# A change to a kernel

A Trainium2 kernel in Tile. Each change is traced through the code before it is run; then its result is given, and at the end why.

## The inputs

From the reference program:

~~~python
D_MODEL = 1024
BATCH = 1
SEQ = 512
DEPTH = 2
RW_HEADS = 8
RW_HEAD = 64
RW_DIM = RW_HEADS * RW_HEAD
RW_LORA_W = 64
RW_LORA_A = 64
RW_LORA_G = 128
RW_SPLITS = [RW_DIM, 2 * RW_DIM, 3 * RW_DIM, 3 * RW_DIM + RW_LORA_W,
             3 * RW_DIM + RW_LORA_W + RW_LORA_A]
SG_GROUPS = 4
SG_CHUNK = 128
SG_GROUP_DIM = 128
SG_DIM = SG_GROUPS * SG_GROUP_DIM
AB_SHIFT_DIM = 3 * RW_DIM + RW_LORA_W + RW_LORA_A + RW_LORA_G
AB_IN_DIM = AB_SHIFT_DIM + 2 * SG_DIM
AB_MIX_DIM = RW_DIM + SG_DIM
MLA_HEADS = 16
MLA_Q_RANK = 256
MLA_KV_RANK = 256
MLA_NOPE = 64
MLA_ROPE = 32
MLA_V = 64
MLA_QK = MLA_NOPE + MLA_ROPE
MLA_IN_DIM = MLA_Q_RANK + MLA_KV_RANK + MLA_ROPE
MLA_MIX_DIM = MLA_HEADS * MLA_V
ROPE_THETA = 10000.0
Q_BLOCK = 128
MEM_LEN = 256
XA_HEADS = 4
XA_HEAD = D_MODEL // XA_HEADS
MOE_GROUPS = 4
MOE_PER_GROUP = 8
MOE_EXPERTS = MOE_GROUPS * MOE_PER_GROUP
MOE_TOPK = 2
MOE_FF = 512
MOE_BLOCK = 128
DN_ALPHA = (2 * DEPTH) ** 0.25
LN_EPS = 1e-5
RMS_EPS = 1e-6
~~~

The reference program's inputs, by name, type and shape:

~~~text
x: float32 [1, 512, 1024]
mem: float32 [1, 256, 1024]
ab_w_in: float32 [1, 1024, 2816]
ab_mu: float32 [1, 1792]
rw_w0: float32 [1, 512]
rw_w2: float32 [1, 64, 512]
rw_a0: float32 [1, 512]
rw_a2: float32 [1, 64, 512]
rw_g2: float32 [1, 128, 512]
rw_k_k: float32 [1, 512]
rw_k_a: float32 [1, 512]
rw_r_k: float32 [1, 8, 64]
rw_gn_g: float32 [1, 512]
rw_gn_b: float32 [1, 512]
sg_ln_g: float32 [1, 4, 128]
sg_ln_b: float32 [1, 4, 128]
sg_ws: float32 [1, 4, 128, 128]
sg_b: float32 [1, 4, 128]
ab_w_out: float32 [1, 1024, 1024]
mla_w_in: float32 [1, 1024, 544]
mla_q_norm: float32 [1, 256]
mla_kv_norm: float32 [1, 256]
mla_wq_b: float32 [1, 256, 1536]
mla_wkv_b: float32 [1, 256, 2048]
mla_w_out: float32 [1, 1024, 1024]
ln1_g: float32 [2, 1024]
ln1_b: float32 [2, 1024]
xa_wq: float32 [2, 1024, 1024]
xa_wkv: float32 [2, 1024, 2048]
xa_wo: float32 [2, 1024, 1024]
ln2_g: float32 [2, 1024]
ln2_b: float32 [2, 1024]
moe_w_group: float32 [2, 1024, 4]
moe_b_group: float32 [2, 4]
moe_w_expert: float32 [2, 1024, 32]
moe_b_expert: float32 [2, 32]
moe_w_gate: float32 [2, 32, 1024, 512]
moe_w_up: float32 [2, 32, 1024, 512]
moe_w_down: float32 [2, 32, 512, 1024]
ln3_g: float32 [2, 1024]
ln3_b: float32 [2, 1024]
~~~

## The kernel

This version passes the check below. Parts that the changes do not touch are left out, as marked.

~~~python
import math
from contextlib import ExitStack, contextmanager
from itertools import islice
import numpy as np
import concourse.bass as bass
import concourse.tile as tile
from concourse import mybir
from concourse.bass import IndirectOffsetOnAxis
F32 = mybir.dt.float32
F32R = mybir.dt.float32r
BF16 = mybir.dt.bfloat16
I32 = mybir.dt.int32
# ... lines 13 to 16 left out
DRAM = bass.MemoryType.DRAM
P = 128
T = 512
NT = T // P
D = 1024
KD = D // P
NE = 32
FF = 512
# ... lines 25 to 32 stand in the diff
    def __init__(self, nc, tc, A, out):
        self.nc, self.tc, self.A, self.out = nc, tc, A, out
        self.rings, self.nsplit = [], 4
        self.lo_eng = nc.vector
        self.keys, self.vals = {}, {}
        self.kept = None
    @contextmanager
    def psums(self, name, **tags):
        with self.tc.tile_pool(name="ps_" + name, bufs=1, space=PSUM, reuse_waits="tile") as ps:
            self.ps, self.pst = ps, tags
            yield
    def keep_psums(self, name, **tags):
        self.kept = ExitStack()
        self.kept.enter_context(self.psums(name, **tags))
    def psum(self, tag, name="ps"):
        return self.ps.tile([P, 512], F32, name=name, tag=tag, bufs=self.pst[tag])
    def pool(self, st, name, side="right"):
        with self.tc.high_priority():
            return st.enter_context(self.tc.tile_pool(name=name, bufs=1, side=side, reuse_waits="tile"))
    def ring(self, st, name, n, at=0):
# ... lines 53 to 57 left out
    def wtile(self, name="wc", dt=F32):
        p, tag, n = r = self.rings.pop(0)
        if n:
            self.rings.append(r)
        return p.tile([P, 2048], dt, name=name, tag=tag, bufs=n or 1)
# ... lines 63 to 66 left out
    def low(self):
        if isinstance(self.lo_eng, list):
            self.lo_eng.append(self.lo_eng.pop(0))
            return self.lo_eng[-1]
        return self.lo_eng
    def wchunk(self, src, shape, name="wc"):
        t = self.wtile(name)
# ... lines 74 to 81 left out
    def gain(self, pool, n, l, tiles=(None, None)):
        return [self.bcast(pool, self.A[f"{n}_{x}"][l], D, f"ln{x}", t=t) for x, t in zip("gb", tiles)]
# ... lines 84 to 89 left out
    def rsqrt(self, *args, **kw):
        return run(self.rsqrt_steps(*args, **kw))
    def rsqrt_steps(self, pool, v, n, eps, name, scale=1.0, op1=ALU.add):
        V = self.nc.vector
# ... lines 94 to 96 left out
        V.tensor_scalar(x, v, scale, eps, op0=ALU.mult, op1=op1)
        yield
        yi = y.bitcast(I32)
        V.tensor_scalar(yi, x.bitcast(I32), 1, None, op0=ALU.logical_shift_right)
# ... lines 101 to 119 left out
        V = self.nc.vector
# ... lines 121 to 126 left out
    def layer_norm(self, *args, **kw):
        run(self.layer_norm_steps(*args, **kw))
    def layer_norm_steps(self, t, scale, g, b, share=256, src=None):
        V, S_, G_ = self.nc.vector, self.nc.scalar, self.nc.gpsimd
        m, r, nm = scale
        c = D - share
        w = slice(c, D)
# ... lines 134 to 136 left out
        parts = [slice(j, min(j + 512, c)) for j in range(0, c, 512)]
        for j, s in enumerate(parts):
            x = src[j][:, :s.stop - s.start] if src else t[:, s]
            V.scalar_tensor_tensor(t[:, s], x, m, g[:, s], op0=ALU.subtract, op1=ALU.mult)
# ... lines 141 to 145 left out
    def tile(self, *args, **kw):
        return self.pool.tile(*args, **kw)
def interleave(*gens):
    gens = [g if isinstance(g, tuple) else (g, 1) for g in gens]
    while gens:
        left = []
        for g, n in gens:
            try:
                for _ in range(n):
                    next(g)
# ... lines 156 to 163 left out
def split(k, hi, lo, src, eng=None):
    k.nc.scalar.copy(hi, src)
    (eng or k.low()).tensor_tensor(lo, src, hi.bitcast(F32), op=ALU.subtract)
def wsplit(k, sp, src, a, n=1024):
    if k.nsplit == 0:
        t = k.wtile("ws", F32R)
        hv, lv = (x.rearrange("p (a b) -> p a b", a=a) for x in (t[:, :n], t[:, n:2 * n]))
# ... lines 171 to 174 left out
    hv = hi[:, :n].rearrange("p (a b) -> p a b", a=a)
# ... lines 176 to 213 left out
def proj_tm(k, sp, w, c0, xh, xl, ntok, tag, consume, by_token=False, order=(0, 1), fine=False):
    nc = k.nc
    pieces, ps = [], {}
    def mm(i, c, wh, wl):
        if i not in ps:
            ps[i] = k.psum(tag, name="ptm")
        for kk in range(2):
            kc = c * 2 + kk
            s = slice(i * P, (i + 1) * P)
            (lh, ll), j = (xh[kc // 4], kc % 4) if isinstance(xh, list) else ((xh, xl), kc)
            mm3(nc, ps[i], lh[:, j, s], ll[:, j, s], wh[:, kk, :], wl[:, kk, :], kc == order[0] * 4, kc == order[1] * 4 + 3)
    for half in order:
        raw = k.wchunk(w[half * 512:(half + 1) * 512, c0:c0 + 512].rearrange("(k p) n -> p k n", p=P),
                       (4, 512), name="wt")
        for q in range(2):
            wh, wl = wsplit(k, sp, raw[:, q * 2:q * 2 + 2, :], 2)
            if by_token:
                pieces.append((half * 2 + q, wh, wl))
# ... lines 232 to 243 left out
def run(gen):
    while True:
        try:
            next(gen)
        except StopIteration as e:
            return e.value
def end_with(k, op, mem, n, stack):
    for i in range(n):
        if i == n - 4:
            k.lo_eng = k.nc.gpsimd
            next(mem)
            k.lo_eng = k.nc.vector
        if i == n - 1:
            k.lo_eng = k.nc.gpsimd
            next(mem)
            k.lo_eng = k.nc.vector
        next(op)
    run(op)
    stack.close()
    k.lo_eng = [k.nc.gpsimd, k.nc.vector]
    run(mem)
    k.lo_eng = k.nc.vector
def out_proj(k, pool, sp, w, yh, yl, gb, tags="ab", order=(0, 1), route=False, fine=False):
    nc = k.nc
    V = nc.vector
    st = [k.ln_stats(pool, i) for i in range(NT)]
    for half in range(2):
        s = slice(half * 512, (half + 1) * 512)
        def consume(i, ps):
            V.scalar_tensor_tensor(k.h[:, i, s], k.h[:, i, s], ALPHA, ps, op0=ALU.mult, op1=ALU.add)
            V.bn_stats(st[i][:, half], k.h[:, i, s])
            if half == 1:
                scale = k.ln_scale(pool, st[i], f"ln_{i}")
                if route:
                    k.router.step(i, scale, *gb)
# ... lines 279 to 281 left out
def memory_keys(k, l, pool, place, mh, ml, tag):
    nc = k.nc
    k.keys[l] = k.dram.tile([P, 4, 1024], F32, name=f"keys{l}")
    t = {}
    def store(h):
        nc.scalar.dma_start(k.keys[l][:, h], t.pop(h).bitcast(F32))
    def consume(b, ps):
        h, kk = divmod(b, 2)
        if kk == 0:
            if h:
                store(h - 1)
            t[h] = place(h)
        v = t[h].rearrange("p (j k n) -> p j k n", j=2, k=2)
        split(k, v[:, 0, kk], v[:, 1, kk], ps[:, :256], nc.vector)
        if b == KD - 1:
            store(h)
    return proj_cm(k, pool, k.A["xa_wkv"][l], 0, D, mh, ml, 256, tag, consume)
def memory_kv(k, l, place, sp, tag):
    nc, A = k.nc, k.A
    mh, ml = (place(n).rearrange("p (k n) -> p k n", k=KD) for n in ("mh", "ml"))
    load_split(k, A["memT"], mh, ml, KD, 256)
    yield
    if l not in k.keys:
        yield from memory_keys(k, l, sp, lambda h: place("keys", h), mh, ml, tag)
    k.vals[l] = k.dram.tile([P, 4, 2, 2, 256], F32, name=f"vals{l}")
    done = []
    def store():
        while done:
            h, i, v = done.pop(0)
            for j in range(2):
                nc.sync.dma_start(k.vals[l][:, h:h + 2, j, i], v[j].bitcast(F32).rearrange("p (h d) -> p h d", h=2))
    for half in range(2):
        def consume(i, ps):
            if half == 1 or i == 0:
                store()
            v = [place(n) for n in ("vh", "vl")]
            split(k, *v, ps, nc.vector)
            done.append((2 * half, i, v))
        yield from proj_tm(k, sp, A["xa_wkv"][l], D + half * 512, mh, ml, 2, tag, consume)
# ... lines 321 to 328 stand in the diff
    for b, _ in enumerate(memory_keys(k, l, None, lambda h: p.tile([P, D], F32R, name=f"kTe{h}", tag=f"last{h % 2}", bufs=1), mh, ml, tag)):
        if b == 3:
            k.lo_eng = k.nc.vector
    k.lo_eng, k.nsplit = k.nc.vector, 4
def cross_attention(k, l, rs):
    nc, tc, A, c = k.nc, k.tc, k.A, k.cst
    V = nc.vector
    M = 256
    NH, HD = 4, 256
    scale = HD ** -0.5
    with ExitStack() as st:
        if k.kept is None:
            k.keep_psums(f"xa{l}", a=4, b=4)
        st.push(k.kept)
        k.kept = None
# ... lines 344 to 346 left out
        if l not in k.vals:
            n = {"mh": 2048, "ml": 2048, "keys": 1024, "vh": 512, "vl": 512}
            run(memory_kv(k, l, lambda what, h=0: base.tile([P, n[what]], F32R, name="m" + what, bufs=1), base, "a"))
        kv = {}
        def load(h):
            kv[h] = [kvp.tile([P, 2, 2, 256], F32R, name=n, tag=n, bufs=2) for n in ("kT", "vm")]
            nc.gpsimd.dma_start(kv[h][0].rearrange("p j k n -> p (j k n)"), k.keys[l][:, h])
            nc.gpsimd.dma_start(kv[h][1], k.vals[l][:, h])
        load(0), load(1)
        with ExitStack() as s2:
# ... lines 357 to 361 left out
            gb = [base.tile([P, D], F32, name=n) for n in ("lng", "lnb")]
# ... lines 363 to 365 left out
            def consume(b, ps):
# ... lines 367 to 370 left out
                V.scalar_tensor_tensor(lo, ps, -scale, hi.bitcast(F32), op0=ALU.mult, op1=ALU.subtract)
            qgen = proj_cm(k, base, A["xa_wq"][l], 0, D, hh, hl, T, "a", consume)
            def scores(h, i2):
# ... lines 374 to 380 left out
                V.tensor_reduce(mx, ps.rearrange("p (j m) -> p j m", j=2), axis=AX.X, op=ALU.min)
# ... lines 382 to 387 left out
            def values(h):
# ... lines 389 to 399 left out
                for m in range(2):
                    t = [pool.tile([P, T], F32R, name=f"pT{m}", tag=n, bufs=2) for n in ("ph", "pl")]
                    split(k, *t, pp[m], V)
                    pT.append(t)
                return pT
            def heads_out(h, pT):
                for d in range(2):
                    po = k.psum("a" if h + 1 < NH else "b", name="po")
                    for m in range(2):
                        v = [kv[h][1][:, j, m, d * P:(d + 1) * P] for j in range(2)]
                        mm3(nc, po, *v, *pT[m], m == 0, m == 1)
                    split(k, oh[:, 2 * h + d], ol[:, 2 * h + d], po)
            ln = []
            op = out_proj(k, base, base, A["xa_wo"][l], oh, ol, ln, route=rs is not None)
            k.nsplit = 0
            next(qgen), next(qgen)
            k.nsplit = 4
            ln += k.gain(base, "ln2", l, gb)
            for h in range(NH):
                scores(h, 0), scores(h, 1)
                fill = qgen if h + 1 < NH else op
                next(fill)
                pT = values(h)
                next(fill)
# ... lines 424 to 426 left out
            run(qgen)
        sk.close()
        if rs is not None:
            k.ring(rs, f"ringC{l}", 4)
            k.router = Router(k, rs, k.pool(st, f"xa{l}r"), l, "a")
        run(op)
        if rs is not None:
            k.router.finish()
class Router:
    def __init__(self, k, rs, tmp, l, tag):
# ... lines 437 to 448 stand in the diff
        for j, n in enumerate(("ln2_g", "ln2_b")):
            nc.sync.dma_start(self.gb[j * KD:(j + 1) * KD, :], A[n][l].rearrange("(k p) -> k p", p=P))
        self.rb = k.bcast(tmp, A["moe_rb"][l], 36, "rb")
        self.ln = {}
        for n in range(EARLY):
            k.ring(rs, f"ring{l}{n}", 1, at=len(k.rings))
    def copy(self, i):
        return self.p.tile([P, KD, P], F32, name=f"hT{i}", tag=f"last{i % 2}", bufs=1)
    def weights(self):
        k, nc, V = self.k, self.k.nc, self.k.nc.vector
        pt = k.psum(self.tag, name="pgb")
        nc.tensor.transpose(pt[:, :2 * KD], self.gb, k.cst["ident"][:2 * KD, :2 * KD])
        col = self.tmp.tile([P, 2 * KD], F32, name="gbcol")
        V.tensor_copy(col, pt[:, :2 * KD])
        w = self.w2
        for j in range(2):
            V.tensor_tensor(w[:, :, j * 36:j * 36 + 36], self.wr, col[:, j * KD:(j + 1) * KD, None].to_broadcast([P, KD, 36]), op=ALU.mult)
        ps = k.psum(self.tag, name="pwgb")
        for kk in range(KD):
            nc.tensor.matmul(ps[:, :72], k.cst["one"], w[:, kk, :], start=(kk == 0), stop=(kk == KD - 1))
        self.sg = self.tmp.tile([P, 36], F32, name="sg")
        V.tensor_copy(self.sg, ps[:, :36])
        self.sb = self.tmp.tile([P, 36], F32, name="sb")
        V.tensor_tensor(self.sb, ps[:, 36:72], self.rb, op=ALU.add)
        self.wg = self.tmp.tile([P, KD, 36], F32, name="wg")
        nc.gpsimd.tensor_copy(self.wg, w[:, :, :36])
    def turn(self, i):
        k, nc = self.k, self.k.nc
        hT = self.hT[i] = self.hT[i] if i in self.hT else self.copy(i)
        for q in range(2):
            pt = k.psum(self.tag, name="ptr")
            for j in range(4):
                kk = q * 4 + j
                nc.tensor.transpose(pt[:, j * P:(j + 1) * P], k.h[:, i, kk * P:(kk + 1) * P], k.cst["ident"])
            nc.scalar.copy(hT[:, q * 4:q * 4 + 4, :], pt.rearrange("p (a b) -> p a b", a=4))
# ... lines 484 to 496 stand in the diff
        hT = self.hT.pop(i)
        for kk in range(KD):
            nc.tensor.matmul(pl[:, :36], hT[:, kk, :], self.wg[:, kk, :], start=(kk == 0), stop=(kk == KD - 1))
        (m, r, nm), g, b = self.ln[i]
        V.scalar_tensor_tensor(self.L[:, i], pl[:, :36], r, self.sb, op0=ALU.mult, op1=ALU.add)
        V.scalar_tensor_tensor(self.L[:, i], self.sg, nm, self.L[:, i], op0=ALU.mult, op1=ALU.add)
    def accumulate(self, i):
        self.k.nc.scalar.activation(self.k.h[:, i], self.k.h[:, i], AF.Copy, scale=ALPHA)
    def step(self, i, scale, g, b):
        self.ln[i] = (scale, g, b)
        if i == 0:
            self.weights()
            return
        self.turn(i - 1)
# ... lines 511 to 524 stand in the diff
    for name, v in parts:
        a = np.asarray(v).reshape(-1, P).T
        CV[name] = off
        off += a.shape[1]
        cols.append(a)
    return np.ascontiguousarray(np.concatenate(cols, 1))
for _n, _o in (("mu", 0), ("w0", 14), ("a0", 18), ("k_k", 22), ("k_a", 26), ("r_k", 30)):
    CV[_n] = _o
NCV = 34
def mix_constants():
# ... lines 535 to 540 left out
    first = [np.tile((np.arange(T) % P != 0), (P, 1)), sel8.reshape(P, -1), p[:, None] <= p[None, :],
# ... lines 542 to 544 left out
    return [np.concatenate([np.asarray(a, np.float32) for a in x], 1) for x in (first, loop)]
MIXA, MIXB = mix_constants()
DECAY = math.exp(-0.5)
def mixer(k):
    nc, tc, A, c = k.nc, k.tc, k.A, k.cst
    V, S_, G_, E = nc.vector, nc.scalar, nc.gpsimd, nc.tensor
# ... lines 551 to 553 left out
    with ExitStack() as st:
# ... lines 555 to 557 left out
        KR = rw.tile([P, 4, 2, T], F32, name="KR")
# ... lines 559 to 567 left out
        def col(name, i):
            return cv[:, CV[name] + i:CV[name] + i + 1]
        with ExitStack() as s1:
            s1.enter_context(k.psums("mix", a=4, b=4))
            pool = k.pool(s1, "mx1")
# ... lines 573 to 581 left out
            def tmp(name):
                return pool.tile([P, T], F32, name=name, tag="tmp", bufs=5)
            def shifted(dst, ps, i):
                S_.activation(dst, ps, AF.Copy, scale=omu[:, i:i + 1])
                V.scalar_tensor_tensor(dst[:, 1:], ps[:, 0:T - 1], col("mu", i), dst[:, 1:], op0=ALU.mult, op1=ALU.add)
# ... lines 587 to 589 left out
            def gates():
                for p in range(4):
                    for t, nm, r in ((vv[:, p], "w0", slice(0, 64)), (Bn[:, p], "a0", slice(64, 128))):
                        ps = k.psum("a", name="plora")
                        E.matmul(ps, wa2[r, p * P:(p + 1) * P], wa[r, :], start=True, stop=True)
                        last = S_.activation(t, ps, AF.Sigmoid, bias=col(nm, p))
                return last
            def decay(p):
                sg = vv[:, p]
                cs, wm1 = tmp("cs"), tmp("wm1")
# ... lines 600 to 602 left out
                V.tensor_tensor(c3, c3, WM[:, p, :, None].to_broadcast([P, NT, P]), op=ALU.subtract)
                V.tensor_tensor(wm1, cs, sg, op=ALU.subtract)
# ... lines 605 to 609 left out
            def take_k(p, ps):
                shifted(Kh[:, p], ps, 4 + p)
                sq = tmp("sq")
                S_.activation(sq, Kh[:, p], AF.Square, scale=col("k_k", p))
# ... lines 614 to 616 left out
            def load():
# ... lines 618 to 620 left out
                for kk in range(KD):
                    split(k, xh[:, kk, :], xl[:, kk, :], raw[:, kk, :])
                V.tensor_scalar(omu, cv[:, CV["mu"]:CV["mu"] + 14], -1.0, 1.0, op0=ALU.mult, op1=ALU.add)
                V.tensor_scalar(oka, cv[:, CV["k_a"]:CV["k_a"] + 4], -1.0, 1.0, op0=ALU.mult, op1=ALU.add)
            run(proj_cm(k, pool, w_in, 1536, P, xh, xl, T, "b", lora, load=load))
# ... lines 626 to 630 left out
            next(kgen)
            last = gates()
# ... lines 633 to 635 left out
            for p in range(4):
                if p:
                    next(kgen)
                with tc.issue_after(last.ins):
                    decay(p)
            run(kgen)
# ... lines 642 to 796 left out
            pr, fl = prep(), filler()
# ... lines 798 to 809 left out
        with ExitStack() as s2:
# ... lines 811 to 820 left out
            def tl(shape, name, bufs=1, p=pool):
                return p.tile([P] + shape, F32, name=name, tag=name, bufs=bufs)
            def chunk(q):
                return slice(q * P, (q + 1) * P)
            def front(q):
                qs = chunk(q)
                F, VT = tl([8, 512], "F", 2), tl([512], "VT", 2)
                X0, X = tl([8, 128], "X0"), tl([8, 128], "X", 2)
# ... lines 829 to 867 left out
            def back(q):
                qs = chunk(q)
                F, VT, X, bv = st_[q]
# ... lines 871 to 915 left out
            def tail(q):
# ... lines 917 to 935 left out
                pg = k.psum("b", name="pg")
# ... lines 937 to 960 left out
            def place(n, h=0):
                if n == "keys":
                    if not keys:
                        keys.append(rw.tile([P, 4096], F32R, name="mkeys", tag="KR", bufs=1))
# ... lines 965 to 989 left out
def mla(k):
    nc, tc, A, c = k.nc, k.tc, k.A, k.cst
    V = nc.vector
    NH = 16
    with ExitStack() as st:
        k.keep_psums("mla", a=4, b=4)
        pool = k.pool(st, "mla")
        rt = pool.tile([P, ROPE.shape[1]], F32, name="rope")
# ... lines 998 to 1080 left out
        for j in range(2):
            pr = k.psum("b", name="prow")
# ... lines 1083 to 1102 left out
        def group(hg):
# ... lines 1104 to 1107 left out
            for i in range(NT):
                ps = k.psum("a", name="pv")
                s = slice(i * P, (i + 1) * P)
# ... lines 1111 to 1115 left out
        def prep(h):
# ... lines 1117 to 1122 left out
            if h % 2 == 0:
                kh, kl = kvp[hg]
                w = slice((g // 2) * P, (g // 2 + 1) * P)
# ... lines 1126 to 1128 left out
                for par, rows in ((0, slice(0, 64)), (1, slice(64, 128))):
                    V.tensor_tensor(kE[par][m % NB][rows, :], ps[rows, :], rrow[rows, :], op=ALU.mult)
            qh, ql = qp[h // 4]
            w = slice((h % 4) * P, (h % 4 + 1) * P)
# ... lines 1133 to 1138 left out
        def scores(h, i):
# ... lines 1140 to 1145 left out
            V.tensor_reduce(mx, ps[:, :n], axis=AX.X, op=ALU.min)
# ... lines 1147 to 1155 left out
        def turn(h, i):
            n = (i + 1) * P
            pe, sm = pes.pop((h, i))
            if i == 0:
                pTs[h] = p2.tile([P, NT, T], F32, name="pT", tag="pT", bufs=2)
            pt = k.psum("b", name="ppt")
            for b in range(i + 1):
                nc.tensor.transpose(pt[:, b * P:(b + 1) * P], pe[:, b * P:(b + 1) * P], c["ident"])
            nc.scalar.copy(pTs[h][:, 0:i + 1, i * P:(i + 1) * P], pt[:, :n].rearrange("p (a b) -> p a b", b=P))
        def values(h):
            hg, g = divmod(h, 8)
            j, m = h % 2, h // 2
            if j == 0:
                pos[m] = k.psum("a", name="po")
            po, pT = pos[m], pTs.pop(h)
            for b in range(NT):
                nc.tensor.matmul(po[j * 64:(j + 1) * 64, b * P:], vt[hg][:, b, g * 64:(g + 1) * 64], pT[:, b, b * P:],
                                 start=(b == 0), stop=(b == NT - 1))
            if j == 1:
                split(k, oh[:, m, :], ol[:, m, :], pos.pop(m))
        units = [(h, i) for h in range(NH) for i in range(NT)]
        prep(0)
        for n in range(len(units) + 5):
# ... lines 1179 to 1185 left out
            if 3 <= n < len(units) + 3:
                turn(*units[n - 3])
# ... lines 1188 to 1193 left out
        mem = memory_kv(k, 1, lambda what, h=0: mm[:, int(what == "ml")] if what in ("mh", "ml")
# ... lines 1195 to 1210 left out
ROPE = rope_tables()
# ... lines 1212 to 1218 left out
    out[:, 0::2] = np.concatenate([nope, pe, sw], -1)[:, 0::2]
    out[:, 1::2] = np.concatenate([pe, sw, nope], -1)[:, 1::2]
    return out.reshape(256, 2048)
class WorkTiles:
    PLACES = {"wy": ("yh0", "yh1", "yl0", "yl1"), "wc": ("C",)}
    def __init__(self, k, pool):
# ... lines 1225 to 1231 stand in the diff
                if name in names:
                    t = self.pool.tile([P, 2048], dt, name=place, tag=place, bufs=1)
                    self.views.update((x, t[:, j * 512:(j + 1) * 512]) for j, x in enumerate(names))
                    return self.views[name]
            self.views[name] = self.pool.tile([P, n], dt, name=name, tag=name, bufs=1)
        return self.views[name]
# ... lines 1238 to 1250 left out
class ExpertWeights:
    def __init__(self, k, l):
        self.k, self.l = k, l
        todo = [(2 * pr + j, what, half) for pr in range(NE // 2) for what in "gud" for half in range(2) for j in range(2)]
        n = len(k.rings)
        self.todo = iter(todo[:7] + todo[8:10] + todo[12:n] + todo[7:8] + todo[10:12] + todo[n:])
        self.ready, self.order, self.last = {}, [], []
        for _ in range(n):
            self.load()
    def load(self):
        k, A, l = self.k, self.k.A, self.l
        key = e, what, half = next(self.todo)
        self.order.append(key)
        name = f"w{what}{l}_{e}_{half}"
        if what == "d":
            src = A["moe_w_down"][l, e].rearrange("(p k) d -> p k d", p=P)[:, half * 2:half * 2 + 2]
            if e < NE - 2 or half == 0:
                self.ready[key] = k.wchunk(src, (2, D), name=name)
                return
            self.ready[key] = k.wtile(name).rearrange("p (a b) -> p a b", a=2)
            self.last.append((self.ready[key], src))
            if len(self.last) == 2:
                for kk in range(2):
                    for t, x in self.last:
                        k.nc.sync.dma_start(t[:, kk], x[:, kk])
        else:
            w = A["moe_w_gate"] if what == "g" else A["moe_w_up"]
            src = w[l, e].rearrange("(p k) f -> p k f", p=P)[:, half * 4:half * 4 + 4]
            self.ready[key] = k.wchunk(src, (4, FF), name=name)
    def take(self, *key):
        if key not in self.ready:
            self.load()
        return self.ready.pop(key)
    def load_until_spare(self):
        rings, size = self.k.rings, len(self.k.rings)
        used = [j for j in range(size) if self.order[j - size] not in self.ready]
        for _ in range(max(j for j in used if rings[j][2] == 1)):
            self.load()
# ... lines 1289 to 1295 stand in the diff
        if name in kept or name in ("rhs0", "rhs1"):
            return (keep if name in kept else pool).tile([P] + list(shape), dt, name=name)
        return (early if name in first else late)(shape, dt)
    V = nc.vector
    L = k.router.L
    gl = L[:, :, 0:4]
    gm = tl([NT], "gm")
    V.tensor_reduce(gm, gl, axis=AX.X, op=ALU.max)
# ... lines 1304 to 1306 left out
    def firsts(x, mb, n, name):
        eq, run = tl([NT, n], name + "e"), tl([NT, n], name + "r")
        V.tensor_tensor(eq, x, mb, op=ALU.is_equal)
        V.tensor_tensor_scan(flat(run), c[f"two{n}"], flat(eq), 0.0, op0=ALU.mult, op1=ALU.add)
        return run
    lim = firsts(gl, gmb, 4, "g")
    V.tensor_scalar(lim, lim, 1.0, 2 * BIG, op0=ALU.is_equal, op1=ALU.mult)
    sel = tl([NT, 4, 8], "sel")
    V.scalar_tensor_tensor(sel, lim[:, :, :, None].to_broadcast([P, NT, 4, 8]), BIG,
                           L[:, :, 4:36].rearrange("p i (g e) -> p i g e", g=4), op0=ALU.subtract, op1=ALU.min)
    sel = sel.rearrange("p i g e -> p i (g e)")
    oo = tl([2, NT, NE], "o32")
    o32 = [oo[:, j] for j in range(2)]
    ohb = tl([NT, NE], "ohb", BF16)
    m = []
    for j in range(2):
        mj = tl([NT], f"m{j}")
        V.tensor_reduce(mj, sel, axis=AX.X, op=ALU.max)
        f = firsts(sel, mj[:, :, None].to_broadcast([P, NT, NE]), NE, f"x{j}")
        if j == 1:
            V.scalar_tensor_tensor(ohb, f, 1.0, o32[0], op0=ALU.is_equal, op1=ALU.add)
        V.tensor_scalar(o32[j], f, 1.0, None, op0=ALU.is_equal)
        if j == 0:
            V.scalar_tensor_tensor(sel, o32[0], -3 * BIG, sel, op0=ALU.mult, op1=ALU.add)
        m.append(mj)
    pr = k.psum("g", name="prank")
    nc.tensor.matmul(pr[:, :(NT + 1) * NE], c["oneb"], c["slotsb"], start=True, stop=False)
    nc.tensor.matmul(pr[:, :NT * NE], c["ltb"], flat(ohb), start=False, stop=False)
    for j in range(NT):
        nc.tensor.matmul(pr[:, (j + 1) * NE:(NT + 1) * NE], c["oneb"], ohb[:, j:j + 1].to_broadcast([P, NT - j, NE]),
                         start=False, stop=(j == NT - 1))
    p3 = pr[:, :(NT + 1) * NE].rearrange("p (i n) -> p i n", n=NE)
    key = tl([2, NT], "key")
    tm = tl([2, NT, NE], "tm")
# ... lines 1341 to 1348 stand in the diff
    rt.update(R=R)
    gs = tl([NT, 4], "gs")
    V.tensor_tensor(gs, gl, gmb, op=ALU.subtract)
    ge = tl([NT, 4], "gx")
    nc.scalar.activation(ge, gs, AF.Exp)
    pg = tl([NT], "pg")
    V.tensor_reduce(pg, ge, axis=AX.X, op=ALU.add)
    V.reciprocal(pg, pg)
    ex = tl([NT], "ex")
    V.tensor_tensor(ex, m[1], m[0], op=ALU.subtract)
    nc.scalar.activation(ex, ex, AF.Exp)
    vals = [tl([NT, 2], f"val{j}") for j in range(2)]
    for j in range(2):
        nc.scalar.copy(vals[j][:, :, 0], c["tokid"])
    gt = [v[:, :, 1] for v in vals]
    V.tensor_scalar(gt[0], ex, 1.0, None, op0=ALU.add)
    V.reciprocal(gt[0], gt[0])
    V.tensor_tensor(gt[0], gt[0], pg, op=ALU.mult)
    V.tensor_tensor(gt[1], gt[0], ex, op=ALU.mult)
    rowoh = hot([NT, P])
    ptb = k.psum("y", name="ptab")
    n = 0
    for j in range(2):
        poh = tl([NT, 16], f"poh{j}")
        V.tensor_reduce(poh, o32[j].rearrange("p i (a b) -> p i a b", b=2), axis=AX.X, op=ALU.add)
        tp = tl([NT, 16], f"tp{j}")
        V.tensor_tensor(tp, poh, c["iota"][:, None, 0:16].to_broadcast([P, NT, 16]), op=ALU.mult)
        row = tl([NT], f"row{j}")
        V.tensor_reduce(row, tp, axis=AX.X, op=ALU.add)
        V.scalar_tensor_tensor(row, row, -2.0 * SPAN, key[:, j], op0=ALU.mult, op1=ALU.add)
        V.tensor_tensor(rowoh, c["code"][:, None, :].to_broadcast([P, NT, P]),
                        row[:, :, None].to_broadcast([P, NT, P]), op=ALU.is_equal)
        rhs = tl([NT, 16, 2], f"rhs{j}")
        V.tensor_tensor(rhs, poh[:, :, :, None].to_broadcast([P, NT, 16, 2]),
                        vals[j][:, :, None, :].to_broadcast([P, NT, 16, 2]), op=ALU.mult)
        for i in range(NT):
            nc.tensor.matmul(ptb[:, :32], rowoh[:, i, :], rhs[:, i].rearrange("p a b -> p (a b)"),
# ... lines 1386 to 1411 stand in the diff
        for i in range(NT):
            k.nc.vector.tensor_scalar(self.C[:, i * P:(i + 1) * P], k.cst["iota"], self.tab()[:, 0:1], -1.0 - i * P,
                                      op0=ALU.subtract, op1=ALU.is_equal)
# ... lines 1415 to 1428 stand in the diff
        for q in range(2):
            pt = k.psum("t", name="px")
            for j in range(4):
                kk = q * 4 + j
                nc.tensor.transpose(pt[:, j * P:(j + 1) * P], self.xg[:, kk::KD], k.cst["ident"])
            nc.vector.tensor_copy(self.xT[:, q * 4:q * 4 + 4, :], pt.rearrange("p (a b) -> p a b", a=4))
    def first(self, what):
        k, nc, col = self.k, self.k.nc, self.col
        M = P // col
        self.ps[what] = ps = k.psum("g", name="p" + what)
        for half in range(2):
            w = [self.wts(j, what, half) for j in range(col)]
            for kk in range(4):
                for j in range(col):
                    nc.tensor.matmul(ps[j * M:(j + 1) * M, :], self.xT[:, half * 4 + kk, j * M:(j + 1) * M],
                                     w[j][:, kk, :], start=(half == 0 and kk == 0), stop=(half == 1 and kk == 3))
        if what == "g":
            self.hh = self.hidden()
            nc.scalar.activation(self.hh, ps, AF.Silu)
        else:
            nc.vector.tensor_mul(self.hh, self.hh, ps)
    def turn_hidden(self):
        k, nc = self.k, self.k.nc
        pt = k.psum("t", name="ph")
        for j in range(4):
            nc.tensor.transpose(pt[:, j * P:(j + 1) * P], self.hh[:, j::FD], k.cst["ident"])
        self.hT = self.hh.rearrange("p (i n) -> p i n", n=P)
        nc.vector.tensor_copy(self.hT, pt.rearrange("p (a b) -> p a b", a=4))
    def second(self):
        k, nc, col = self.k, self.k.nc, self.col
        M = P // col
        py = [k.psum("y", name=f"py{n}") for n in range(2)]
        for half in range(2):
            w = [self.wts(j, "d", half) for j in range(col)]
            for kk in range(2):
                for n in range(2):
                    for j in range(col):
                        nc.tensor.matmul(py[n][j * M:(j + 1) * M, :], self.hT[:, half * 2 + kk, j * M:(j + 1) * M],
                                         w[j][:, kk, n * 512:(n + 1) * 512],
                                         start=(half == 0 and kk == 0), stop=(half == 1 and kk == 1))
        self.y = []
        for n in range(2):
            yh, yl = (self.work(f"{x}{n}", F32R) for x in ("yh", "yl"))
            nc.scalar.activation(yh, py[n], AF.Copy, scale=self.tab()[:, 1:2])
            nc.vector.scalar_tensor_tensor(yl, py[n], self.tab()[:, 1:2], yh.bitcast(F32), op0=ALU.mult, op1=ALU.subtract)
            self.y.append((yh, yl))
    def scattered(self, i, n, ps, start):
        yh, yl = self.y[n]
        for y, last in ((yh, False), (yl, True)):
            self.k.nc.tensor.matmul(ps, self.C[:, i * P:(i + 1) * P], y, start=start and not last, stop=last)
    def combine(self, first=0, tags="cccccccc"):
        k = self.k
        for m, tag in enumerate(tags):
            i, n = first + m // 2, m % 2
            s = slice(n * 512, (n + 1) * 512)
            pc = k.psum(tag, name="pc")
            self.scattered(i, n, pc, True)
            k.nc.vector.tensor_add(k.h[:, i, s], k.h[:, i, s], pc)
def overflow(k, pool, work, l, rt):
    nc, tc, A, c = k.nc, k.tc, k.A, k.cst
    V = nc.vector
    cap = CAP
    NB = 16
    def tl(shape, name, dt=F32):
        return pool.tile([P] + list(shape), dt, name="o" + name)
    cnt = rt["R"][:, NT]
    nb = tl([NE], "nb")
    V.tensor_scalar(nb, cnt, float(cap), None, op0=ALU.is_gt)
# ... lines 1497 to 1501 left out
    V.tensor_tensor(base, inc, nb, op=ALU.subtract)
    nt = tl([1], "nt", I32)
    V.tensor_copy(nt, inc[:, NE - 1:NE])
    R = rt["R"][:, :NT]
    t = tl([NT, NE], "t")
    V.tensor_scalar(t, R, float(cap), -1.0e6, op0=ALU.is_lt, op1=ALU.mult)
    V.scalar_tensor_tensor(t, R, -float(cap), t, op0=ALU.add, op1=ALU.add)
    b128 = tl([NE], "b128")
    V.tensor_scalar(b128, base, 128.0, None, op0=ALU.mult)
    V.tensor_tensor(t, t, b128[:, None, :].to_broadcast([P, NT, NE]), op=ALU.add)
    key = tl([2, NT], "key")
    tm = tl([NT, NE], "tm")
    for j in range(2):
        V.tensor_tensor(tm, rt["o32"][j], t, op=ALU.mult)
        V.tensor_reduce(key[:, j], tm, axis=AX.X, op=ALU.add)
# ... lines 1517 to 1519 left out
    with tc.For_i(0, n, 1):
        c128 = tl([1], "c128")
        V.tensor_scalar(c128, cur, 128.0, None, op0=ALU.mult)
        koff = tl([2, NT], "koff")
        V.tensor_scalar(koff, key, c128, None, op0=ALU.subtract)
        le = tl([NE], "le")
        V.tensor_scalar(le, inc, cur, None, op0=ALU.is_le)
        ex = tl([1], "ex")
        V.tensor_reduce(ex, le, axis=AX.X, op=ALU.add)
        V.tensor_scalar(ex, ex, float(l * NE), None, op0=ALU.add)
        wi = tl([2, KD], "wi")
        V.scalar_tensor_tensor(wi[:, 0], ex.to_broadcast([P, KD]), float(D), c["krow"], op0=ALU.mult, op1=ALU.add)
        V.scalar_tensor_tensor(wi[:, 1, :FD], ex.to_broadcast([P, FD]), float(FF), c["frow"], op0=ALU.mult, op1=ALU.add)
        V.tensor_copy(wi[:, 1, FD:], wi[:, 1, :KD - FD])
        wx = tl([2, KD], "wx", I32)
        V.tensor_copy(wx, wi)
        po = k.psum("t", name="povt")
        m = 0
        for j in range(2):
            for i in range(NT):
                oh = pool.tile([P, P], F32, name="ooh", tag="ooh", bufs=2)
                V.tensor_scalar(oh, c["iota"], koff[:, j, i:i + 1], None, op0=ALU.is_equal)
                nc.tensor.matmul(po[:, :2], oh, rt["vals"][j][:, i, :], start=(m == 0), stop=(m == 7))
# ... lines 1543 to 1548 stand in the diff
            src = A[{"g": "moe_w_gate", "u": "moe_w_up", "d": "moe_w_down"}[what]]
            for kk in range(nk):
                col = half * nk + kk
                nc.gpsimd.indirect_dma_start(
# ... lines 1553 to 1561 stand in the diff
    V = nc.vector
    h = k.h
    with ExitStack() as st:
        st.enter_context(k.psums(f"moe{l}", g=2, t=2, y=2, c=2))
        sp = st.enter_context(ExitStack())
        pool = k.pool(sp, f"moe{l}")
        rp = k.pool(sp, f"rt{l}")
        rt = {}
        n = len(k.rings)
        for j in range(EARLY, RD):
            k.ring(rs, f"ring{l}{j}", 1, at=n)
# ... lines 1573 to 1593 stand in the diff
                x.first("g")
                x.first("u")
                if n:
                    X[n - 1].combine(0, "ccyy")
                if n == len(X) - 2:
# ... lines 1599 to 1611 stand in the diff
        def accumulator(i):
            sums[i] = [k.psum("cgty"[i], name=f"pacc{i}") for n in range(2)]
            for n in range(2):
                nc.tensor.matmul(sums[i][n], k.cst["ident"], h[:, i, n * 512:(n + 1) * 512], start=True, stop=False)
        accumulator(0)
        x.second()
        x.scatter()
        g = k.bcast(pool, A["ln3_g"][l], D, "g3", t=work.get("xT"))
        b = k.bcast(pool, A["ln3_b"][l], D, "b3", tag="xg")
        if filler:
            next(filler)
# ... lines 1623 to 1627 left out
        mv = [rp.tile([P, 2, 2], F32, name=f"mv3_{j}", tag=f"mv3_{j}") for j in range(2)]
        def stats(j):
            for i in range(2 * j, 2 * j + 2):
                st3 = k.ln_stats(rp, i)
# ... lines 1632 to 1636 left out
        def scales(j):
            r = yield from k.rsqrt_steps(rp, mv[j][:, :, 1], 2, 1e-5, f"ln3_{j}")
            nm = rp.tile([P, 2], F32, name=f"nm3_{j}", tag=f"nm3_{j}")
# ... lines 1640 to 1642 left out
        def norms(j):
            for i in range(2 * j, 2 * j + 2):
                yield from k.layer_norm_steps(h[:, i, :], scale[j][i % 2], g, b, src=sums[i], share=448 if last else 256)
                if last:
                    nc.sync.dma_start(k.out[i * P:(i + 1) * P, :], h[:, i, :])
        scale = {}
        with tc.manual_schedule(engines={mybir.EngineType.SP, mybir.EngineType.DVE}) if last else ExitStack():
            run(stats(0))
            interleave((scales(0), 2), stats(1))
            interleave((scales(1), 2), norms(0))
            run(norms(1))
        if filler:
            run(filler)
CST = {}
def constants():
    parts = []
    off = 0
    def add(name, a):
        nonlocal off
        a = np.asarray(a, np.float32).reshape(P, -1)
        CST[name] = (off, a.shape[1])
        off += a.shape[1]
        parts.append(a)
# ... lines 1666 to 1669 left out
    add("iota", np.tile(p, (P, 1)))
    e = np.arange(NE)
    add("code", np.tile(p // CAP * SPAN + p % CAP, (P, 1)))
    add("slot", np.tile(e * SPAN, (P, 1)))
    add("slots", np.tile(np.concatenate([np.tile(e * SPAN / P, NT), 0 * e]), (P, 1)))
# ... lines 1675 to 1681 left out
def build(nc, tc, A, out, phases):
    k = B(nc, tc, A, out)
    with ExitStack() as st:
        k.dram = st.enter_context(tc.tile_pool(name="dram", bufs=1, space=DRAM))
        k.st = st
        k.const = k.pool(st, "const", side="left")
        ct = k.const.tile([P, CONST.shape[1]], F32, name="cst")
        k.cst = {n: ct[:, o:o + s] for n, (o, s) in CST.items()}
        for n in ("lt", "one", "slots"):
            k.cst[n + "b"] = k.const.tile([P, CST[n][1]], BF16, name=n + "b")
        def load_constants():
            nc.sync.dma_start(ct, A["cst"])
            for n in ("lt", "one", "slots"):
                nc.vector.tensor_copy(k.cst[n + "b"], k.cst[n])
# ... lines 1696 to 1698 left out
        k.h = k.const.tile([P, NT, D], F32, name="h")
        k.ring(st, "ringA", 2)
        for ph in phases:
# ... lines 1702 to 1705 left out
            elif ph[0] == "moe":
                with ExitStack() as rs:
                    k.ring(rs, "ringC", 4)
                    with k.psums("rt", a=4), ExitStack() as tmp:
                        tp = k.pool(tmp, "rtest")
                        k.router = Router(k, rs, tp, ph[1], "a")
                        one, zero = (tp.tile([P, D], F32, name=n) for n in ("ones", "zeros"))
                        nc.vector.memset(one, 1.0)
                        nc.vector.memset(zero, 0.0)
                        for i in range(NT):
                            k.router.step(i, (zero[:, :1], one[:, :1], zero[:, :1]), one, zero)
                        k.router.finish()
# ... lines 1718 to 1732 left out
            elif ph[0] == "store":
# ... lines 1734 to 1754 left out
def kernel(**inputs):
# ... lines 1756 to 1759 left out
    for n, v in host_layout(inputs).items():
        arrays[f"in_{n}_dram"] = v
        A[n] = nc.dram_tensor(f"in_{n}_dram", v.shape, mybir.dt.from_np(v.dtype), kind="ExternalInput").ap()
# ... lines 1763 to 1767 left out
~~~

## The check

Each version is built for the chip and then run in the instruction-level simulator with its race detector on. The run must end, and the outputs must be finite and agree with the reference within bounds. A version can fail by a data race, a semaphore race, a deadlock, NaN or inf, wrong values, a read of memory that it has not written, or a refusal by the build. The simulator fills memory that was never written with NaN and refuses most reads of bytes that still belong to an earlier tile. Tile gives a tile its slot at its first write; tiles of one tag take their slots in the order in which the code first writes them, while other ready work may be reordered; a deadlock over slots is found when the kernel is built. The race detector takes semaphore waits and drains, with what follows from them, as order. Queue order serves between TensorE's matmuls and transposes, except in the row-tile case below; on another engine it does not order a compute instruction's write after an earlier compute instruction's read, whatever the distance. It also counts as data races, when nothing orders them, two engines on one PSUM bank and 32-partition quadrant, reads included; two matmuls from different row tiles of one tiling mode into one bank and quadrant; and two Pool instructions in which different Q7 cores both read or both write the same 16 partitions, the cores being counted from each operand's start partition. A wait on an engine's compute instruction covers its earlier compute instructions. Most reads of SBUF or PSUM bytes last written under another tensor's name are refused, padding included.

## Change 1, to the kernel above

~~~diff
--- before.py
+++ after.py
@@ -25,8 +25,8 @@
 FD = FF // P
 CAP = 64
 SPAN = 1024
-RD = 7
-EARLY = 2
+RD = 10
+EARLY = 5
 ALPHA = 4 ** 0.25
 BIG = 1.0e30
 class B:
@@ -321,8 +321,7 @@
     store()
 def early_keys(k, l, tag):
     p = k.router.p
-    mh, ml = (p.tile([P, (NT - 1) * D], F32R, name=n, tag=t, bufs=1)[:, :KD * 256].rearrange("p (k n) -> p k n", k=KD)
-              for n, t in (("mh", "hhi"), ("ml", "hlo")))
+    mh, ml = (k.wtile(n, F32R).rearrange("p (k n) -> p k n", k=KD) for n in ("mh", "ml"))
     k.lo_eng, k.nsplit = k.nc.gpsimd, 0
     load_split(k, k.A["memT"], mh, ml, KD, 256)
     yield
@@ -437,12 +436,13 @@
         self.k, self.tag, self.tmp = k, tag, tmp
         nc, A = k.nc, k.A
         self.p = p = k.pool(rs, f"hs{l}", side="left")
-        hhi = p.tile([P, NT - 1, D], F32R, name="hhi")
         self.L = p.tile([P, NT, 36], F32, name="L")
         self.hT = {0: self.copy(0)}
         v = self.copy(1).rearrange("p a b -> p (a b)")
-        hlo = p.tile([P, NT - 1, D], F32R, name="hlo")
-        k.hhi, k.hlo = ([t[:, i] for i in range(NT - 1)] for t in (hhi, hlo))
+        k.rows = k.dram.tile([1 + T, D], F32, name=f"rows{l}")
+        zero = tmp.tile([P, KD], F32, name="zero")
+        nc.vector.memset(zero, 0.0)
+        nc.scalar.dma_start(k.rows[0:1].rearrange("o (p k) -> (o p) k", k=KD), zero)
         self.wr, self.w2 = (v[:, o:o + KD * n].rearrange("p (k n) -> p k n", k=KD) for o, n in ((0, 36), (KD * 36, 72)))
         self.gb = v[:2 * KD, KD * 108:KD * 108 + P]
         nc.sync.dma_start(self.wr, A["moe_wr"][l].rearrange("(k p) n -> p k n", p=P))
@@ -484,13 +484,8 @@
     def norm(self, i, share=256):
         k = self.k
         k.layer_norm(k.h[:, i, :], *self.ln[i], share=share)
-    def split(self, i):
-        k = self.k
-        if i == NT - 1:
-            for j, t in enumerate((k.hhi, k.hlo)):
-                t.append(self.p.tile([P, D], F32R, name=f"last{j}", tag=f"last{j}", bufs=1))
-        k.nc.scalar.copy(k.hhi[i], k.h[:, i])
-        k.nc.gpsimd.tensor_tensor(k.hlo[i], k.h[:, i], k.hhi[i].bitcast(F32), op=ALU.subtract)
+    def store(self, i):
+        self.k.nc.scalar.dma_start(self.k.rows[1 + i * P:1 + (i + 1) * P], self.k.h[:, i])
     def logits(self, i):
         k, nc, V = self.k, self.k.nc, self.k.nc.vector
         pl = k.psum(self.tag, name="plog")
@@ -511,14 +506,14 @@
         if i >= 2:
             self.logits(i - 2)
         self.norm(i - 1)
-        self.split(i - 1)
+        self.store(i - 1)
     def finish(self):
         n = NT - 1
         self.turn(n)
         self.logits(n - 1)
         self.logits(n)
         self.norm(n, D)
-        self.split(n)
+        self.store(n)
 CV = {}
 def cvec_layout(parts):
     cols, off = [], 0
@@ -1225,7 +1220,6 @@
         self.pool, self.views = pool, {}
         k.rings += [(pool, n, 0) for n in self.PLACES]
         self.early, self.late = self.scratch("xg", D), self.scratch("xT", D)
-        self.get("G", F32R)
     def get(self, name, dt=F32, n=512):
         if name not in self.views:
             for place, names in self.PLACES.items():
@@ -1289,7 +1283,7 @@
 def routing(k, pool, keep, work, rt, l):
     nc, A, c = k.nc, k.A, k.cst
     h = k.h
-    kept = ("tab", "key", "R", "o32", "val0", "val1")
+    kept = ("tab", "idx", "key", "R", "o32", "val0", "val1")
     first = ("ge", "gr", "sel", "x0e", "x0r", "x1e", "x1r", "ohb", "tm")
     early, late, hot = work.early, work.late, work.scratch("hh", FF)
     def tl(shape, name, dt=F32):
@@ -1341,8 +1335,6 @@
     V.tensor_tensor(tm.rearrange("p j i n -> p j (i n)"), oo.rearrange("p j i n -> p j (i n)"),
                     pr[:, None, :NT * NE].to_broadcast([P, 2, NT * NE]), op=ALU.mult)
     V.tensor_reduce(key.rearrange("p j i -> p (j i)"), tm.rearrange("p j i n -> p (j i) n"), axis=AX.X, op=ALU.add)
-    rt.update(key=key, o32=o32)
-    yield
     R = tl([NT + 1, NE], "R")
     V.tensor_tensor(R[:, :NT], p3[:, :NT], c["slot"][:, None, :].to_broadcast([P, NT, NE]), op=ALU.subtract)
     V.tensor_copy(R[:, NT], p3[:, NT])
@@ -1386,26 +1378,18 @@
                              start=(n == 0), stop=(n == 7))
             n += 1
     tab = tl([16, 2], "tab")
-    V.tensor_copy(tab, ptb[:, :32].rearrange("p (a b) -> p a b", b=2))
-    rt.update(tab=tab, vals=vals)
+    pt2 = ptb[:, :32].rearrange("p (a b) -> p a b", b=2)
+    idx = tl([16], "idx", I32)
+    V.tensor_copy(idx, pt2[:, :, 0])
+    V.tensor_copy(tab, pt2)
+    rt.update(key=key, o32=o32, tab=tab, idx=idx, vals=vals)
 class ExpertRows:
-    def __init__(self, k, pool, work, key, first, rows, tab, wts, col):
-        self.k, self.pool, self.key, self.first_row, self.rows = k, pool, key, first, rows
-        self.tab, self.wts, self.col = tab, wts, col
+    def __init__(self, k, pool, work, tab, idx, wts, col):
+        self.k, self.pool = k, pool
+        self.tab, self.idx, self.wts, self.col = tab, idx, wts, col
         self.work = work.get
         self.hidden = lambda: work.get("hh")
         self.ps = {}
-    def select(self):
-        k, pool, V = self.k, self.pool, self.k.nc.vector
-        io, off = self.rows, self.key
-        if self.first_row != 0.0:
-            off = pool.tile([P, 2, NT], F32, name="koff", tag="koff", bufs=2)
-            V.tensor_scalar(off, self.key, self.first_row, None, op0=ALU.subtract)
-        self.G = G = self.work("G", F32R).rearrange("p (i n) -> p i n", n=P)
-        for i in range(NT):
-            V.tensor_scalar(G[:, i], io, off[:, 0, i:i + 1], None, op0=ALU.is_equal)
-            r = V.scalar_tensor_tensor(G[:, i], io, off[:, 1, i:i + 1], G[:, i].bitcast(F32), op0=ALU.is_equal, op1=ALU.add)
-        return r
     def scatter(self):
         k = self.k
         self.C = self.work("C", F32R)
@@ -1415,14 +1399,8 @@
     def gather(self):
         k, nc = self.k, self.k.nc
         self.xg = self.pool.tile([P, D], F32, name="xg", tag="xg", bufs=1)
-        for n in range(2):
-            s = slice(n * 512, (n + 1) * 512)
-            pg = k.psum("t", name="pg")
-            for i in range(NT):
-                for hv, last in ((k.hhi, False), (k.hlo, True)):
-                    nc.tensor.matmul(pg, self.G[:, i, :], hv[i][:, s], start=(i == 0 and not last), stop=(i == NT - 1 and last))
-            r = nc.scalar.copy(self.xg[:, s], pg)
-        return r
+        nc.gpsimd.indirect_dma_start(out=self.xg, out_offset=None, in_=k.rows[:, :],
+                                     in_offset=IndirectOffsetOnAxis(ap=self.idx(), axis=0))
     def turn(self):
         k, nc = self.k, self.k.nc
         self.xT = self.work("xT", n=D).rearrange("p (i n) -> p i n", n=P)
@@ -1543,6 +1521,8 @@
                 m += 1
         tg = tl([2], "tg")
         V.tensor_copy(tg, po[:, :2])
+        ti = tl([1], "ti", I32)
+        V.tensor_copy(ti, po[:, 0:1])
         def wts(j, what, half):
             nk, nf = (2, D) if what == "d" else (4, FF)
             v = k.same_tile("wo").rearrange("p (a b) -> p a b", a=nk)
@@ -1553,9 +1533,9 @@
                     out=v[:, kk, :], out_offset=None, in_=src.rearrange("l e r f -> (l e r) f"),
                     in_offset=IndirectOffsetOnAxis(ap=wx[:, 1 if what == "d" else 0, col:col + 1], axis=0))
             return v
-        x = ExpertRows(k, pool, work, key, c128, c["iota"], lambda: tg, wts, 1)
+        x = ExpertRows(k, pool, work, lambda: tg, lambda: ti, wts, 1)
         x.hidden = lambda: x.xg[:, :FF]
-        x.select(), x.scatter(), x.gather(), x.turn(), x.first("g"), x.first("u"), x.turn_hidden(), x.second(), x.combine()
+        x.scatter(), x.gather(), x.turn(), x.first("g"), x.first("u"), x.turn_hidden(), x.second(), x.combine()
         V.tensor_scalar(cur, cur, 1.0, None, op0=ALU.add)
 def moe(k, rs, l, last, filler=None):
     nc, tc, A = k.nc, k.tc, k.A
@@ -1573,21 +1553,16 @@
         work = WorkTiles(k, pool)
         st.enter_context(tc.manual_schedule(engines={mybir.EngineType.SP}))
         W = ExpertWeights(k, l)
-        X = [ExpertRows(k, pool, work, None, 2.0 * SPAN * pr, k.cst["code"], lambda pr=pr: rt["tab"][:, pr],
+        X = [ExpertRows(k, pool, work, lambda pr=pr: rt["tab"][:, pr], lambda pr=pr: rt["idx"][:, pr:pr + 1],
                         lambda j, what, half, pr=pr: W.take(2 * pr + j, what, half), 2)
              for pr in range(NE // 2)]
         with ExitStack() as s1:
-            route = routing(k, k.pool(s1, f"rtt{l}"), rp, work, rt, l)
-            next(route)
-            for x in X:
-                x.key = rt["key"]
-            with tc.issue_after(X[0].select().ins):
-                gathered = X[0].gather()
-                run(route)
-            with tc.issue_after(gathered.ins):
-                for i in range(NT):
-                    k.router.accumulate(i)
+            routing(k, k.pool(s1, f"rtt{l}"), rp, work, rt, l)
+            X[0].gather()
+            for i in range(NT):
+                k.router.accumulate(i)
             X[0].turn()
+            X[1].gather()
         with tc.manual_schedule(engines={mybir.EngineType.PE}):
             for n, x in enumerate(X):
                 more = n + 1 < len(X)
@@ -1599,13 +1574,16 @@
                     X[n - 1].combine(2, "cccc")
                     W.load_until_spare()
                     overflow(k, pool, work, l, rt)
-                if more:
-                    X[n + 1].select(), X[n + 1].gather()
+                    X[n + 1].gather()
+                    x.turn_hidden(), x.second(), x.scatter(), X[n + 1].turn()
+                    continue
                 x.turn_hidden()
-                if n and n != len(X) - 2:
+                if n:
                     X[n - 1].combine(2, "cccc")
                 if more:
                     X[n + 1].turn()
+                    if n + 3 < len(X):
+                        X[n + 2].gather()
                     x.second()
                     x.scatter()
         sums = {}
~~~

### Trace

1. The diff in order.
- `RD` 7→10, `EARLY` 2→5: three more [P,2048] weight rings, and the Router opens five of them early.
- `early_keys`: `mh`, `ml` move from the tags `hhi`/`hlo` to `k.wtile` slots.
- `Router.__init__`: `hhi` and `hlo` go; a DRAM tile `rows` [513,1024] and an SBUF tile `zero` [P,8] arrive.
- `Router.split` becomes `store`, a DMA on the ACT queue.
- `WorkTiles`: `G` goes.
- `routing`: no longer a generator; new `idx` [P,16] I32.
- `ExpertRows`: `select` goes; `gather` becomes an indirect DMA.
- `overflow`: new `ti` [P,1] I32.
- `moe`: gathers are issued earlier, and pair 14 gets its own branch.

2. Do the indices name the right rows? `scatter` tests `iota - tab == -1.0 - i*P`, so column 0 of the table is token+1, and 0 where a slot is empty. `store(i)` writes rows `1 + i*P` to `1 + (i+1)*P`, so token t stands in row t+1. For i=0 these are rows 1 to 128, for i=3 rows 385 to 512. Row 0 is for empty slots. The largest index is 512 in a tile of 513 rows, so no index is out of bounds.

3. Are all 513 rows written before the gather? Row 0 is viewed by `rearrange("o (p k) -> (o p) k", k=KD)` as [128,8], which matches `zero`, which a memset fills first. `step(1..3)` store rows of tokens 0 to 2 and `finish` stores tile 3, each after its norm. Every byte is under the name `rows`. The Trainium skill's DMA page says that sharing a queue is no substitute for a wait when one DMA reads what an earlier DMA wrote, and that the dependent DMA must wait for the full completion count; here both ends are accesses of one Tile DRAM tile, and Tile derives that wait. Closed.

4. `accumulate` scales `k.h` in place. Could it spoil a store? Store reads `k.h[:, i]` by DMA and the activation writes the same tile, a write after read that Tile tracks; the removed `issue_after(gathered.ins)` only steered priority. The gathered values come from `rows`, normalized and unscaled, as `hhi`+`hlo` were.

5. `idx`: `V.tensor_copy(idx, pt2[:, :, 0])` reads PSUM with VectorE and writes SBUF as I32, then `tab` is read by the same engine from the same bank. Both are legal reads. The value is a sum of one-hot products, and the passing `C` comparison already needs it exactly integral. `idx` is in `kept`, so it lies in `rp` and outlives `s1`. `ti` in `overflow` is the same cast from `po[:, 0:1]` and precedes its gather in the loop.

6. Gather operand forms: `out=self.xg` is [P,1024], the offset is [P,1] I32 on axis 0, and the source is [513,1024]. The weight loads of `overflow` use the same form on the Pool queue with an int32 column. The DRAM source is now a pool tile, and whether the builder demands anything more of it is not shown. The Trainium skill's DMA page assigns indirect DMA to GPSIMD, which is where it is issued.

7. The `xg` slot, bufs=1. Before the loop: X0 gather, X0 turn, X1 gather. n=0: X1 turn, X2 gather (0+3<16). n=5: X6 turn, X7 gather. n=12: X13 turn, X14 gather (15<16). n=13: X14 turn, no gather (16<16 is false). n=14: `overflow` writes its own `xg`, then X15 gather, turn_hidden, second, scatter, X15 turn, `continue`. n=15: `more` is false, and the later code runs `second`. Each turn precedes the next gather, so no gather waits for a slot that only a later-written turn would free. The routing scratch in `xg` is read in full before X0's gather.

8. Does `overflow` harm pair 14? Its `turn` call rewrites `xT`, which X14 has already consumed in `first("g")` and `first("u")`. Its hidden tile is `xg[:, :FF]`, so X14's `hh` survives. X13's second combine precedes its new `C` and `yh`. The moved gather keeps X15's `xg` out of the loop.

9. Weight order with three more rings. Lines 53 to 57 are left out; one entry per buffer (2 + 2 + 4 + 10, with two work places) is consistent with `rings[j][2] == 1`, giving n=20. The first loads are `todo[:7]`, 8, 9, 12..19, 7, 10, 11: that is 7+2+8+1+2=20, and the last two, both `d` halves of pair 0, still fall on `wy` and `wc`. From 20 on the order equals the take order, so `take`'s single load always brings its key.

10. Does `load_until_spare` run out of work? At n=14 after `first("u")`, keys 0 to 175 are taken and loaded; 16 remain. Size is 18, and the last single-buffer entry then stands at index 15, so 15 loads run, 176 to 190. Key 190 is expert 30's second `d` half, whose DMA is deferred; 191 is loaded at its take into the spare slot that `overflow` used, and then both DMAs start. Matmuls read them only after both takes. All slots refilled had consumers earlier in the code, so no cycle forms. It fits with one load left.

11. `early_keys`: `mh` and `ml` stay live while rings turn. Is their slot reached again? With `nsplit` 0, the key weights (1024 by 1024) need 4 raw tiles of [P,2048] and 8 `ws` tiles (hi and lo of 1024 each). With `mh`, `ml` and one raw `memT` tile the sum is 15; two raw pieces would make 16. The ring has 18, so no wrap reaches `mh` on this count. `proj_cm` and `load_split` are left out, so the count rests on shapes. The former occupants are last-pair weights, whose reads come earlier.

12. Space: `hhi`+`hlo` are 24 KiB removed, `G` 2 KiB removed; three rings add 24 KiB, `idx` and `zero` about 100 bytes. In the Router phase the two 24 KiB amounts cancel. No growth.

13. Leftovers: the `last0`/`last1` tags still carry hT copies and later `kTe` tiles; only the tail hi/lo tiles left them. No PSUM tag gains a use; `gather` drops two `t` uses. Removing the only shown `yield` makes `routing` a plain call, as `moe` now calls it. The early gathers outside the PE manual block are Pool work, joined to the transposes by Tile's waits.

14. Weighing: no step reached a failure. The tightest places are the ring count of step 11, which might deadlock if the left-out helpers take more tiles than counted there, and the DRAM tile as an indirect source. The riskiest new access is the gather of `k.rows` through `self.idx()`, closed by the four stores plus the zero row covering indices 0 to 512. The forecast is a pass.

Verdict before the run: it passes the check (chance of passing: 77 in 100).

### Result

The version passed the check. It also gave the right result on a Trainium2 chip.

## Why change 1 passed

A near version deadlocked:

~~~text
DeadlockException: Deadlock detected!
Tile xg_6657 (needed by I-6597, BassTileLoopBlock from kernel.py::1498) is waiting for a slot of tag 'xg' (without tag= or offset=, a tile's tag is its name) of pool 'moe0' (bufs=1); all of that tag's slots are held by xg_6407.
If the tiles on a line above must be live at the same time, raise bufs= for their tag or give some of them another tag.
  line 1739, in kernel: with tile.TileContext(nc) as tc:
~~~

From that version to this one:

~~~diff
--- before.py
+++ after.py
@@ -1575,10 +1575,13 @@
                     W.load_until_spare()
                     overflow(k, pool, work, l, rt)
+                    X[n + 1].gather()
+                    x.turn_hidden(), x.second(), x.scatter(), X[n + 1].turn()
+                    continue
                 x.turn_hidden()
-                if n and n != len(X) - 2:
+                if n:
                     X[n - 1].combine(2, "cccc")
                 if more:
                     X[n + 1].turn()
-                    if n + 2 < len(X):
+                    if n + 3 < len(X):
                         X[n + 2].gather()
                     x.second()
~~~

The break was nearest in the single `xg` slot: `gather` takes it with `tag="xg", bufs=1`, and `overflow` runs its own `x.gather()` inside `tc.For_i`. A tile keeps the slot until its last reader, here the transposes in `turn`, is done, since Tile's release of a tile depends on all its accessors. That there is one slot comes from the code's `bufs=1` and from the message.

In the near version the guard was `if n + 2 < len(X)`. At n=13 it reads 15 < 16, so X[15] gathers. At n=14 `overflow` runs before `X[n + 1].turn()`, the reader that frees X[15]'s rows. The loop block waits for the slot and the read comes after the loop. The message names `BassTileLoopBlock` as needing `xg_6657`, with all slots held by `xg_6407`; by the order of the code that is X[15]'s tile, the last to take the tag before the loop.

This version writes `if n + 3 < len(X)`: 15 < 16 at n=12 still gathers X[14], and 16 < 16 at n=13 gathers nothing. X[14] is turned at n=13, so the slot is free when `overflow` runs. `X[n + 1].gather()` then stands after `overflow`, and `X[n + 1].turn()` follows in the same branch before `continue`.

The trace in hindsight. The forecast was right. Step 7 decided it, with step 8's "keeps X15's `xg` out of the loop"; step 14 nevertheless ranked other places as tightest.

False: step 3, "rows of tokens 0 to 2": those stores cover token tiles 0 to 2, tokens 0 to 383, rows 1 to 384. Step 4, "only steered priority": `issue_after` adds NoSync ordering edges on the engine. Step 9, "both `d` halves of pair 0": the pair has four `d` keys; the last two loads are the half-1 keys of experts 0 and 1. Step 11, "last-pair weights": by the count of step 10 the 18 slots last held keys 174 to 191, and 174 to 179 are the half-1 `u` keys and the `d` keys of pair 14; their reads still come earlier.

Steps 9, 10 and 11 rested partly on left-out lines (`ring`, `same_tile`, `proj_cm`, `load_split`). The pass settles that no slot deadlock arises there, and that the builder accepts `k.rows` as an indirect source.

To carry over. When a gather into a bufs=1 tag is issued an iteration earlier, evaluate its guard at the trips beside any loop block that takes the same tag, and check that the tile's last reader is written before that block.
